# A change to a kernel

A Trainium2 kernel in raw Bass. Each change is traced through the code before it is run; then its result is given, and at the end why.

## The inputs

From the reference program:

~~~python
D_MODEL = 1024
BATCH = 1
SEQ = 256
DEPTH = 2
MOBA_HEADS = 8
HEAD_DIM = D_MODEL // MOBA_HEADS
ROT_DIM = HEAD_DIM // 4
ROPE_THETA = 500000.0
MOBA_BLOCK = 256
MOBA_TOPK = 3
MOBA_Q_CHUNK = 32
DSA_HEADS = 8
DSA_KV_HEADS = 2
DSA_TOPK_MAX = 256
DSA_Q_CHUNK = 128
IDX_HEADS = 8
IDX_DIM = 64
IDX_ROT_DIM = IDX_DIM // 4
D_FF = -(-8 * D_MODEL // (3 * 256)) * 256
MOBA_W = MOBA_HEADS * HEAD_DIM
DSA_QW = DSA_HEADS * HEAD_DIM
DSA_KVW = DSA_KV_HEADS * HEAD_DIM
IDX_QW = IDX_HEADS * IDX_DIM
IN_SIZES = (MOBA_W, MOBA_W, MOBA_W, DSA_QW, DSA_KVW, DSA_KVW, IDX_QW, IDX_DIM, IDX_HEADS, D_MODEL, D_MODEL)
N_IN = 3 * MOBA_W + DSA_QW + 2 * DSA_KVW + IDX_QW + IDX_DIM + IDX_HEADS + 2 * D_MODEL
N_MOD = 6
NORM_EPS = 1e-6
NEG_INF = -1e30
kernel_name = "hybrid_moba_dsa_gated_block"
_drawn_inputs = setup_inputs
def setup_inputs(seed: int = 0) -> dict:
    key = jax.random.key(seed)
    ks = jax.random.split(key, 16)
    f32 = jnp.float32
    x = jax.random.normal(ks[0], (BATCH, SEQ, D_MODEL), f32)
    c = jax.random.normal(ks[1], (BATCH, D_MODEL), f32)
    offset = jax.random.randint(ks[2], (BATCH, 1), 0, 4096, dtype=jnp.int32)
    positions = (offset + jnp.arange(SEQ, dtype=jnp.int32)[None, :]).astype(jnp.int32)
    def nrm(k, shape, fan_in):
        return jax.random.normal(k, shape, f32) * (fan_in ** -0.5)
    def gain(k):
        return 1.0 + 0.05 * jax.random.normal(k, (DEPTH, D_MODEL), f32)
    return {
        "x": x,
        "c": c,
        "positions": positions,
        "w_ada": nrm(ks[3], (DEPTH, D_MODEL, N_MOD * D_MODEL), D_MODEL),
        "b_ada": 0.01 * jax.random.normal(ks[4], (DEPTH, N_MOD * D_MODEL), f32),
        "g_pre_mix": gain(ks[5]),
        "g_post_mix": gain(ks[6]),
        "w_in": nrm(ks[7], (DEPTH, D_MODEL, N_IN), D_MODEL),
        "w_out": nrm(ks[8], (DEPTH, D_MODEL, D_MODEL), D_MODEL),
        "g_pre_ffn": gain(ks[9]),
        "g_post_ffn": gain(ks[10]),
        "w_gate": nrm(ks[11], (DEPTH, D_MODEL, D_FF), D_MODEL),
        "w_up": nrm(ks[12], (DEPTH, D_MODEL, D_FF), D_MODEL),
        "w_down": nrm(ks[13], (DEPTH, D_FF, D_MODEL), D_FF),
    }
def setup_inputs(seed=0):
    import zlib
    import numpy as np
    out = dict(_drawn_inputs(seed))
    spreads = {}
    factors = {}
    for name, (base, spread) in spreads.items():
        noise = np.random.default_rng([zlib.crc32(name.encode()), seed]).standard_normal(out[name].shape)
        drawn = base * np.exp(spread * noise) if base else spread * noise
        out[name] = __import__('jax').numpy.asarray(drawn.astype(out[name].dtype))
    for name, factor in factors.items():
        out[name] = (out[name] * factor).astype(out[name].dtype)
    return out
~~~

## The kernel

This version passes the check below. Parts that the changes do not touch are left out, as marked.

~~~python
from contextlib import ExitStack
import numpy as np
import concourse.bass as bass
from concourse import mybir
P = 128
D = 1024
SEQ = 256
DEPTH = 2
TT = SEQ // P
KT = D // P
DH = 128
HALF = DH // 4 // 2
IH, IDH = 8, 64
IHALF = IDH // 4 // 2
# ... lines 15 to 20 left out
SCALE = DH ** -0.5
KV_HEADS = 2
# ... lines 23 to 29 stand in the diff
UNITS = FFN_UNIT + 3 * N_FF
RAW, RING = 3, 5
PIECE = 1024
PARTS = 6
ADA_RING = 2
START = 2 * KT
# ... lines 36 to 42 left out
SH1, SC1, GT1, SH2, SC2, GT2 = range(6)
# ... lines 44 to 49 left out
def two_pi_parts():
    rest, parts = 2 * np.pi, []
    for low in (9, 21, 33, 45):
        part = np.floor(rest * 2.0 ** low) / 2.0 ** low
# ... lines 54 to 58 left out
ROUND = 1.5 * 2.0 ** 23
# ... lines 60 to 75 stand in the diff
            return ctx.enter_context(nc.sbuf_tensor(name, shape, dt))
        def sem(name):
            return ctx.enter_context(nc.semaphore(name))
        ps = ctx.enter_context(nc.psum_tensor("ps", [P, 8, 512], F32))
        QKT, SCO, PTB, OUT = 4, 5, 6, 7
        raw = sb("raw", [P, RAW, UNIT])
        w_hi = sb("w_hi", [P, RING, UNIT], F32R)
        w_lo = sb("w_lo", [P, RING, UNIT], F32R)
        ada = sb("ada", [P, ADA_RING, PIECE])
        x = sb("x", [P, TT, D])
        t_hi = sb("t_hi", [P, KT, SEQ], F32R)
        t_lo = sb("t_lo", [P, KT, SEQ], F32R)
        mixed = sb("mixed", [P, TT, D])
        scale_t = sb("scale_t", [P, D])
# ... lines 90 to 95 stand in the diff
        kiw = sb("kiw", [P, TT, SMALL])
        kid = sb("kid", [P, TT, 2, IDH])
        kiT = sb("kiT", [P, SEQ])
        region = sb("region", [P, 4 * SEQ])
        qiT = region[:, :].rearrange("p (b n) -> p b n", b=4)
        sx = region[:, 0:3 * P]
# ... lines 102 to 107 stand in the diff
        ffn_s = relu[:, :, 0:256]
        score = sb("score", [P, 3 * P])
        keep = sb("keep", [P, 3 * P])
# ... lines 111 to 116 left out
        causal = const[:, P:4 * P]
        inv_freq = const[:, 4 * P:4 * P + HALF]
        ones = sb("ones", [P, P])
        pos = sb("pos", [P, TT], I32)
        cT = sb("cT", [P, KT])
        cs = sb("cs", [P, KT])
# ... lines 123 to 129 left out
        gtmp = kiT[:, :].rearrange("p (t n) -> p t n", t=TT)
        max8 = sb("max8", [P, 2, 8])
        ssq = sb("ssq", [P, TT])
        rstd = sb("rstd", [P, TT])
# ... lines 134 to 138 left out
        s_const = sem("const_landed")
# ... lines 140 to 152 stand in the diff
        s_pool = sem("pool_chain")
# ... lines 154 to 170 left out
        s_gated = sem("head_gated")
# ... lines 172 to 175 left out
        s_adause = sem("ada_used")
# ... lines 177 to 182 stand in the diff
        s_qT = sem("qk_turned")
        s_logit = sem("index_logits")
        s_sco = sem("scores")
        s_prT = sem("prob_turned")
        s_av = sem("head_out")
        s_turn = sem("act_turned")
# ... lines 189 to 198 stand in the diff
            if n < START - ADA_RING:
                return start_at[n], s_pro[n - ADA_RING], 16
            return ada[:, n % ADA_RING, :], s_ada[n % ADA_RING], 16 * (2 + (n - START + ADA_RING) // ADA_RING)
        def mm_no(c, t):
# ... lines 203 to 214 stand in the diff
        def wait_multiplied(eng, U):
            l, u = U // UNITS, U % UNITS
            if u in used_units:
                eng.wait_ge(s_used, l * N_USED + used_units.index(u) + 1)
# ... lines 219 to 229 left out
        def _(sp):
            pieces = [0]
            def load_unit(l, u):
                U = l * UNITS + u
                if U >= DEPTH * UNITS:
                    return
                if U >= RAW:
# ... lines 237 to 277 stand in the diff
            sp.wait_ge(s_out, 16 * TT)
        @block.gpsimd
        def _(pool):
            links = [0]
            def link(ins):
# ... lines 283 to 299 stand in the diff
                if i in (0, 2):
# ... lines 301 to 303 left out
            def inverse_rms(n):
# ... lines 305 to 311 left out
                for step in range(NEWTON):
                    link(nc.gpsimd.tensor_scalar(e, y, u, y, ALU.mult, ALU.mult))
                    ins = nc.gpsimd.tensor_scalar(y, e, 1.5, y, ALU.subtract, ALU.mult)
# ... lines 315 to 322 stand in the diff
            th, turns, r, quarter, high, low, part = (ang[:, i] for i in range(7))
            for t in range(TT):
                ins = nc.gpsimd.tensor_scalar(th[:, t, :], inv_freq, posf[:, t:t + 1], None, ALU.mult)
# ... lines 326 to 344 left out
            for w, c_t, s_t, step in ((HALF, cos_t, sin_t, 1), (IHALF, icos_t, isin_t, HALF // IHALF)):
                for i in range(2):
                    nc.gpsimd.tensor_copy(c_t[:, :, i * w:(i + 1) * w], cosine[:, :, ::step])
# ... lines 348 to 383 stand in the diff
            def split_hi(l, u):
                U = l * UNITS + u
                if U >= DEPTH * UNITS:
                    return
                n = KT * SMALL if U % UNITS == 0 else UNIT
                act.wait_ge(s_raw[U % RAW], 16 * (U // RAW + 1))
                if U >= RING:
                    wait_multiplied(act, U - RING)
                nc.scalar.activation(w_hi[:, U % RING, 0:n], raw[:, U % RAW, 0:n], ACT.Copy).then_inc(s_hi, 1)
            def copy_chunk(l, c, t):
                act.wait_ge(s_mm, l * N_MM + mm_no(c, t))
                src = ps[:, (c % 2) + 2 * t, :]
                if c == 0:
                    nc.scalar.activation(kiw[:, t, :], src[:, 0:SMALL], ACT.Copy).then_inc(s_pj, 1)
                    return
                dst = pj[:, c % 3, t, :]
                if c == 1:
                    act.wait_ge(s_turn, l * N_TURN + turn_no("h1", 3))
                elif c == 4:
                    act.wait_ge(s_iT, l * 3 + 3)
# ... lines 404 to 410 stand in the diff
                    nc.scalar.activation(dst[:, 0:256], src[:, 0:256], ACT.Copy)
                    nc.scalar.activation(vb[:, t, :], src[:, 256:512], ACT.Copy).then_inc(s_pj, 1)
                elif not is_pair(c):
                    nc.scalar.activation(dst[:, 0:384], src[:, 0:384], ACT.Copy)
                    nc.scalar.activation(dst[:, 384:512], src[:, 384:512], ACT.Tanh, scale=0.5).then_inc(s_pj, 1)
# ... lines 416 to 420 left out
            def softmax_exp(l, v):
# ... lines 422 to 425 left out
                if n > 1:
                    act.wait_ge(s_gated, n - 1)
# ... lines 428 to 431 left out
            def copy_probT(l, v):
                act.wait_ge(s_prT, l * HEADS + v + 1)
                if v:
                    act.wait_ge(s_av, l * HEADS + v)
                else:
                    act.wait_ge(s_iacc, 4 * l + 4)
                nc.scalar.activation(probT, ps[:, PTB, 0:3 * P], ACT.Copy).then_inc(s_pT, 1)
            def copy_qkT(l, c):
                act.wait_ge(s_qT, l * N_QT + c - 1)
# ... lines 441 to 448 stand in the diff
                nc.scalar.activation(kiT[:, :], ps[:, OUT, 0:SEQ], ACT.Copy).then_inc(s_iqk, 1)
                for i, bank in enumerate((QKT, PTB)):
                    act.wait_ge(s_iT, l * 3 + 2 + i)
                    nc.scalar.activation(region[:, 512 * i:512 * i + 512], ps[:, bank, :], ACT.Copy).then_inc(s_iqk, 1)
# ... lines 453 to 459 left out
            def act_hi(l, kind, i, dst, src):
                act.wait_ge(s_turn, l * N_TURN + turn_no(kind, i))
                nc.scalar.activation(dst, src, ACT.Copy).then_inc(s_act_hi, 1)
# ... lines 463 to 471 left out
            def sum_squares(n, t, src):
# ... lines 473 to 476 left out
                dst = junk if n >= 2 else ps[:, 0:2, :].rearrange("p b n -> p (b n)")
# ... lines 478 to 498 left out
            for l in range(DEPTH):
# ... lines 500 to 538 left out
                for j in range(N_FF):
# ... lines 540 to 543 left out
                    for t in range(TT):
# ... lines 545 to 548 left out
                        nc.scalar.activation(ffn_s[:, t, :], ps[:, QKT + t, 0:256], ACT.Silu).then_inc(s_silu, 1)
# ... lines 550 to 555 left out
        def _(dve):
# ... lines 557 to 561 left out
            def split_lo(l, u):
                U = l * UNITS + u
                if U >= DEPTH * UNITS:
                    return
                n = KT * SMALL if U % UNITS == 0 else UNIT
                dve.wait_ge(s_hi, U + 1)
# ... lines 568 to 599 stand in the diff
                a = rope_a[:, 0:TT * heads * width].rearrange("p (t h w) -> p t h w", t=TT, h=heads)
# ... lines 601 to 615 left out
                dve.wait_ge(s_roped, done)
            def rope(l, c):
                done = l * N_ROPE + c + 1
# ... lines 619 to 621 left out
                if c == 0:
# ... lines 623 to 625 left out
                    src = kiw[:, :, 0:2 * IHALF].rearrange("p t (h w) -> p t h w", h=1)
                    dst = [(kid[:, t, :, 0:IHALF], kid[:, t, :, IHALF:2 * IHALF]) for t in range(TT)]
# ... lines 628 to 637 left out
                rotate(v[:, :, :, 0:2 * HALF],
                       [(v[:, t, :, 0:HALF], v[:, t, :, HALF:2 * HALF]) for t in range(TT)],
                       2, 2 * HALF, cos_t, sin_t, done)
            def mask_scores(l, v):
                n = l * HEADS + v
# ... lines 643 to 667 stand in the diff
                dve.wait_ge(s_gated, l * HEADS + v + 1)
# ... lines 669 to 680 left out
            def take_top(last):
                for t, cols in enumerate((slice(0, P), slice(P, 3 * P))):
                    ins = nc.vector.max(max8[:, t, :], score[:, cols])
                link(ins)
                for t, cols in enumerate((slice(0, P), slice(P, 3 * P))):
                    ins = nc.vector.match_replace(score[:, cols], max8[:, t, :], score[:, cols], TAKEN)
                link(ins)
                if last:
                    link(nc.vector.tensor_scalar(keep[:, :], score[:, :], 0.5 * TAKEN, NEG, ALU.is_gt, ALU.mult))
                    link(nc.vector.tensor_tensor(keep[:, :], keep[:, :], causal, ALU.add))
            def act_lo(l, kind, i, dst, src, hi):
                dve.wait_ge(s_act_hi, l * N_TURN + turn_no(kind, i))
                nc.vector.tensor_tensor(dst, src, hi.bitcast(F32), ALU.subtract).then_inc(s_act_lo, 1)
            def h_lo(l, kind, t):
                for i in range(2):
                    at = (slice(None), slice(4 * i, 4 * i + 4), slice(t * P, (t + 1) * P))
                    act_lo(l, kind, 2 * t + i, t_lo[at], ps[:, PTB + i, :].rearrange("p (k n) -> p k n", k=4), t_hi[at])
# ... lines 698 to 703 left out
            def scaled(t):
                nc.vector.tensor_tensor(hbuf[:, t, :], x[:, t, :], scale_t[:, :], ALU.mult).then_inc(s_dve, 1)
                links[0] += 1
                made[t] = links[0]
            def normed(n, t):
                dve.wait_ge(s_rstd, n + 1)
# ... lines 710 to 717 stand in the diff
                dve.wait_ge(s_sq, n + 1)
                nc.vector.tensor_tensor(hbuf[:, t, :], ps[:, 2 * t:2 * t + 2, :].rearrange("p b n -> p (b n)"),
                                        gate_t[:, :], ALU.mult).then_inc(s_dve, 1)
                links[0] += 1
                made[t] = links[0]
            def added(l, mid, n, t):
                dve.wait_ge(s_rstd, n + 1)
                dve.wait_ge(s_dve, made[t])
                nc.vector.scalar_tensor_tensor(out=x[:, t, :], in0=hbuf[:, t, :], scalar=rstd[:, t:t + 1],
# ... lines 727 to 773 stand in the diff
                    if s >= N_CHUNK:
                        mix_lo(l, s - N_CHUNK)
# ... lines 776 to 781 left out
                    if is_head(s - 3):
                        gate_head(l, s - 3, 0)
# ... lines 784 to 806 stand in the diff
                    if j:
# ... lines 808 to 810 left out
                    for t in range(TT):
                        dve.wait_ge(s_silu, 2 * (l * N_FF + j) + t + 1)
                        if j:
                            dve.wait_ge(s_turn, l * N_TURN + turn_no("m", 2 * (j - 1) + t))
# ... lines 815 to 829 stand in the diff
        def _(pe):
            def product(dst, hi, lo, w_h, w_l, first, last):
# ... lines 832 to 834 left out
            def project(l, c, t):
                units = chunk_units(c)
                cols = SMALL if c == 0 else 512
                bank = (c % 2) + 2 * t
                if c < 2:
# ... lines 840 to 846 stand in the diff
                    pe.wait_ge(s_pj, l * N_MM + mm_no(c - 2, t))
                per = KT // len(units)
                for k in range(KT):
                    if c == 0 and k % 4 == 0:
                        pe.wait_ge(s_act_lo, l * N_TURN + turn_no("h1", 2 * t + k // 4))
# ... lines 852 to 877 left out
            def turn_h(l, kind, t):
                for i in range(2):
                    pe.wait_ge(s_h, 8 * l + (0 if kind == "h1" else 4) + 2 * t + i + 1)
                    if t:
                        pe.wait_ge(s_act_lo, l * N_TURN + turn_no(kind, i))
# ... lines 883 to 908 left out
                ins.then_inc(s_logit, 1)
# ... lines 910 to 923 stand in the diff
                n = l * HEADS + v
# ... lines 925 to 930 left out
            def weigh_values(l, c, b):
                v = vhead(c, b)
                n = l * HEADS + v
# ... lines 934 to 954 stand in the diff
                    pe.wait_ge(s_act_lo, l * N_TURN + turn_no("mix", i - 1))
                turn(ps[:, QKT, :],
                     [mixed[:, t, (2 * i + k) * P:(2 * i + k + 1) * P] for k in range(2) for t in range(TT)], s_turn)
            def out_unit(l, i, t):
                pe.wait_ge(s_act_lo, l * N_TURN + turn_no("mix", i))
                if i == 0:
                    pe.wait_ge(s_pj, l * N_MM + mm_no(N_CHUNK - 1, t))
                down(l, OUT_UNIT + i, t, m_hi[:, i % 2], m_lo[:, i % 2], i == 0, i == KT // 2 - 1)
            def up(l, j, t):
# ... lines 964 to 966 left out
                for k in range(KT):
                    if j == 0 and k % 4 == 0:
                        pe.wait_ge(s_act_lo, l * N_TURN + turn_no("h2", 2 * t + k // 4))
# ... lines 970 to 978 left out
            def turn_m(l, j, t):
                pe.wait_ge(s_m, 2 * (l * N_FF + j) + t + 1)
                pe.wait_ge(s_act_lo, l * N_TURN + (turn_no("m", 2 * (j - 1) + t) if j else turn_no("h2", 2 + t)))
                turn(ps[:, PTB + t, :], [ffn_m[:, t, k * P:(k + 1) * P] for k in range(2)], s_turn)
            def down_chunk(l, j, t):
                pe.wait_ge(s_act_lo, l * N_TURN + turn_no("m", 2 * j + 1))
# ... lines 985 to 997 stand in the diff
                project(l, 1, 0)
                turn_h(l, "h1", 1)
# ... lines 1000 to 1052 left out
def laid_out(x, c, positions, w_ada, b_ada, g_pre_mix, g_post_mix, w_in, w_out, g_pre_ffn, g_post_ffn,
# ... lines 1054 to 1056 left out
    sizes = (D, D, D, D, KV_HEADS * DH, KV_HEADS * DH, IH * IDH, IDH, IH, D, D)
# ... lines 1058 to 1065 stand in the diff
            k = rows.shape[0] // P
# ... lines 1067 to 1105 left out
~~~

## The check

Each version is built for the chip and then run in the instruction-level simulator with its race detector on. The run must end, and the outputs must be finite and agree with the reference within bounds. A version can fail by a data race, a semaphore race, a deadlock, NaN or inf, wrong values, a read of memory that it has not written, or a refusal by the build. The simulator fills memory that was never written with NaN and refuses most reads of bytes that still belong to an earlier tile.

## Change 1, to the kernel above

~~~diff
--- before.py
+++ after.py
@@ -23,7 +23,9 @@
 UNIT = 2048
 SMALL = IDH + IH
 N_CHUNK = 15
-MOBA0, DSA0 = 3, 11
+FIRST_HEAD = 3
+HEAD_CHUNKS = ([(False, h) for h in range(4)] + [(True, 0), (False, 4), (True, 2), (False, 5)]
+               + [(True, 4), (False, 6), (True, 6), (False, 7)])
 N_FF = FF // 256
 OUT_UNIT = 1 + 2 * (N_CHUNK - 1)
 FFN_UNIT = OUT_UNIT + KT // 2
@@ -60,16 +62,21 @@
 PI_IN = 3.1415925
 SPLITS = {2: [u + RING for u in (0, 1, 2)]} | {s: [u + RING for u in chunk_units(s - 1)] for s in range(3, N_CHUNK + 1)} \
     | {N_CHUNK + 1: [OUT_UNIT + RING], N_CHUNK + 2: [OUT_UNIT + 1 + RING]}
-MIX_PARTS = (GT1, SC2, SH2)
-MIX_PIECES = {1: (3, 0), 2: (1, 2), 3: (1, 1)} | {s: (1, 1) for s in (5, 6, 7, 8, 10, 11, 12, 13)}
-MIX_TABLES = (4, 9)
-FFN_PARTS = (GT2, SC1, SH1)
-FFN_PIECES = {j: 4 for j in (0, 1, 3, 4, 6, 7)}
-FFN_TABLES = (2, 5)
+MADE = [(0, SC1), (0, SH1)] + [p for l in range(DEPTH) for p in (
+    (l, GT1), (l, SC2), (l, SH2), (l, GT2), (l + 1, SC1), (l + 1, SH1))][:PARTS * DEPTH - 2]
+MIX_PIECES = {1: (3, 0)} | {s: (1, 1) for s in (2, 3, 4)} | {s: (1, 0) for s in (5, 6, 7, 8)} \
+    | {s: (1, 1) for s in range(9, 14)} | {14: (1, 0)}
+MIX_TABLES = (5, 11)
+TOP_STEPS = range(5, 9)
+def ffn_pieces(l):
+    if l + 1 < DEPTH:
+        return (3, 2, 3, 2, 3, 2, 3, 2, 2, 2, 0), (4, 8)
+    return (1, 1, 1, 1, 1, 1, 1, 1, 0, 0, 0), (9,)
 def up_splits(j):
     ahead = [OUT_UNIT + 2 + RING, OUT_UNIT + 3 + RING] if j == 0 else [down_unit(j - 2) + RING] if j > 1 else []
     return ahead, [up_unit(j) + RING, up_unit(j) + 1 + RING]
-HEADS = 16
+ATTENDED = [(dsa, h + b) for dsa, h in HEAD_CHUNKS for b in range(1 + dsa)]
+HEADS = len(ATTENDED)
 def hybrid_decoder_trunk(nc, x_in, c_in, pos_in, const_in, w_ada, b_ada, gains, w_stream, out):
     with ExitStack() as ctx:
         def sb(name, shape, dt=F32):
@@ -90,6 +97,7 @@
         shift_t = sb("shift_t", [P, D])
         gate_t = sb("gate_t", [P, D])
         acc = sb("acc", [P, D])
+        tables = (gate_t, scale_t, shift_t)
         pj = sb("pj", [P, 3, TT, 512])
         hbuf = pj[:, :, :, :].rearrange("p b t n -> p b (t n)")
         junk = hbuf[:, 2, :]
@@ -102,6 +110,7 @@
         prob = region[:, 3 * P:6 * P]
         qkT = sb("qkT", [P, 512])
         kbT = sb("kbT", [P, 512])
+        wide_c = (qkT, kbT)
         vb = sb("vb", [P, TT, 256])
         relu = sb("relu", [P, 2, 3 * P])
         probT = relu[:, 0, :]
@@ -140,13 +149,14 @@
         s_x = sem("x_landed")
         s_raw = [sem(f"raw_landed{i}") for i in range(RAW)]
         s_ada = [sem(f"ada_landed{i}") for i in range(ADA_RING)]
-        s_bias = sem("bias_landed")
-        s_bias1 = sem("bias1_landed")
+        s_bias = [sem(f"bias_landed{i}") for i in range(3)]
+        s_bias0 = [sem(f"first_bias_landed{i}") for i in range(2)]
         s_gain0 = sem("first_gain_landed")
         s_gain = sem("gain_landed")
         s_pro = [sem(f"start_piece_landed{i}") for i in range(PRO_OTHER)]
         s_out = sem("out_stored")
-        s_zero = sem("acc_zeroed")
+        s_zero = sem("sum_zeroed")
+        s_shift = sem("shift_table")
         s_reduced = sem("modulation_reduced")
         s_ang = sem("angles")
         s_rope_t = sem("rotary_tables")
@@ -177,6 +187,7 @@
         s_table = sem("table_made")
         s_dve = sem("dve_chain")
         s_ones = sem("ones_set")
+        s_wide = sem("wide_c_made")
         s_mm = sem("projected")
         s_used = sem("unit_used")
         s_iT = sem("index_turned")
@@ -189,10 +200,11 @@
         s_y = sem("sublayer_out")
         s_up = sem("up_projected")
         s_adasum = sem("modulation_summed")
+        s_fed = sem("shift_piece_used")
         N_MM, N_ROPE, N_QT, N_TURN = 2 * N_CHUNK, N_CHUNK, N_CHUNK - 2, 12 + 2 * N_FF
-        start_at = ([ada[:, i, :] for i in range(ADA_RING)]
-                    + [raw[:, i // 2, (i % 2) * PIECE:(i % 2 + 1) * PIECE] for i in range(2 * RAW)]
-                    + [mixed[:, t, :] for t in range(TT)] + [hbuf[:, i, :] for i in range(3)] + [region[:, :]])
+        start_at = ([ada[:, i, :] for i in range(ADA_RING)] + [mixed[:, t, :] for t in range(TT)]
+                    + [hbuf[:, i, :] for i in range(3)] + [region[:, :]]
+                    + [raw[:, i // 2, (i % 2) * PIECE:(i % 2 + 1) * PIECE] for i in range(2 * RAW)])
         def piece_at(n):
             if n < ADA_RING:
                 return start_at[n], s_ada[n], 16
@@ -203,12 +215,15 @@
             return 2 * t + c + 1 if c < 2 else 2 * c + t + 1
         def turn_no(kind, i):
             return {"h1": 0, "mix": 4, "h2": 8, "m": 12}[kind] + i + 1
+        def is_head(c):
+            return FIRST_HEAD <= c < N_CHUNK
+        def is_pair(c):
+            return is_head(c) and HEAD_CHUNKS[c - FIRST_HEAD][0]
         def vhead(c, b=0):
-            return c - MOBA0 if c < DSA0 else 8 + 2 * (c - DSA0) + b
-        def is_head(c):
-            return MOBA0 <= c < N_CHUNK
-        def is_pair(c):
-            return DSA0 <= c < N_CHUNK
+            dsa, h = HEAD_CHUNKS[c - FIRST_HEAD]
+            return ATTENDED.index((dsa, h + b))
+        def last_head(c):
+            return vhead(c, 1 if is_pair(c) else 0)
         used_units = ([chunk_units(c)[0] for c in range(1, N_CHUNK)] + [OUT_UNIT + i for i in range(KT // 2 - 1)]
                       + sorted([up_unit(j) for j in range(N_FF)] + [down_unit(j) for j in range(N_FF - 1)]))
         N_USED = len(used_units)
@@ -237,41 +252,48 @@
                     sp.wait_ge(s_lo, U - RAW + 1)
                 n = KT * SMALL if U % UNITS == 0 else UNIT
                 sp.dma_start(raw[:, U % RAW, 0:n], w_stream[U // UNITS, U % UNITS, :, 0:n]).then_inc(s_raw[U % RAW], 16)
-            def load_pieces(l, part, count):
+            def load_pieces(count):
                 for _ in range(count):
                     n = pieces[0]
+                    l, part = MADE[n // KT]
                     dst, landed, _ = piece_at(n)
-                    if n >= START - ADA_RING:
-                        sp.wait_ge(s_adause, n - START + ADA_RING + 1 if n < START else n - ADA_RING + 1)
+                    if n >= START + ADA_RING:
+                        sp.wait_ge(s_adause, n - KT - ADA_RING + 1)
+                    elif n >= START:
+                        sp.wait_ge(s_fed, n - KT - ADA_RING + 1)
+                    elif n >= START - ADA_RING:
+                        sp.wait_ge(s_adause, n - START + ADA_RING + 1)
                     k = n % KT
                     sp.dma_start(dst, w_ada[l, k * P:(k + 1) * P, part * D:(part + 1) * D]).then_inc(landed, 16)
                     pieces[0] += 1
             sp.dma_start(cT[:], c_in).then_inc(s_c, 16)
-            load_pieces(0, SC1, KT)
+            load_pieces(2)
             sp.dma_start(const[:], const_in).then_inc(s_const, 16)
             sp.dma_start(pos[:], pos_in).then_inc(s_const, 16)
+            load_pieces(KT - 2)
             sp.dma_start(x[:, :, :], x_in).then_inc(s_x, 16)
-            load_pieces(0, SH1, KT)
+            load_pieces(KT)
             for u in range(RAW):
-                sp.wait_ge(s_adause, ADA_RING + 2 * u + 2)
+                sp.wait_ge(s_fed, 2 * u + 2)
                 load_unit(0, u)
             for l in range(DEPTH):
                 for u in range(RAW, RING):
                     load_unit(l, u)
-                load_pieces(l, MIX_PARTS[0], sum(MIX_PIECES[1]))
+                load_pieces(sum(MIX_PIECES[1]))
                 for s in range(2, N_CHUNK + 3):
                     for half in range(2):
                         for u in SPLITS[s][:-1] if half == 0 else SPLITS[s][-1:]:
                             load_unit(l, u)
                         if s in MIX_PIECES:
-                            load_pieces(l, MIX_PARTS[(s > 4) + (s > 9)], MIX_PIECES[s][half])
+                            load_pieces(MIX_PIECES[s][half])
                 for j in range(N_FF):
                     ahead, behind = up_splits(j)
-                    for u in ahead + behind:
+                    many = ffn_pieces(l)[0][j]
+                    for u in ahead + behind[:1]:
                         load_unit(l, u)
-                    i = (j > 2) + (j > 5)
-                    if j in FFN_PIECES and (i == 0 or l + 1 < DEPTH):
-                        load_pieces(l + (i > 0), FFN_PARTS[i], FFN_PIECES[j])
+                    load_pieces(min(many, 1))
+                    load_unit(l, behind[1])
+                    load_pieces(max(many - 1, 0))
             for t in range(TT):
                 sp.wait_ge(s_xup, 4 * (DEPTH - 1) + 3 + t)
                 sp.dma_start(out[t], x[:, t, :]).then_inc(s_out, 16)
@@ -283,17 +305,23 @@
                 ins.then_inc(s_pool, 1)
                 links[0] += 1
                 pool.wait_ge(s_pool, links[0])
-            def seed(buf, n, l, part):
+            zeroed = [0]
+            def seed(buf, l, part, landed):
                 nc.gpsimd.memset(buf[:, :], 0.0).then_inc(s_zero, 1)
-                pool.wait_ge(s_zero, n + 1)
-                pool.dma_start(buf[0:1, :], b_ada[l:l + 1, part * D:(part + 1) * D]).then_inc(s_bias1 if n == 1 else s_bias, 16)
-            def reduce(n, table):
-                pool.wait_ge(s_adause, KT * (n + 1))
-                nc.gpsimd.partition_all_reduce(table[:, :], acc[:, :], P, bass.bass_isa.ReduceOp.add).then_inc(s_reduced, 1)
+                zeroed[0] += 1
+                pool.wait_ge(s_zero, zeroed[0])
+                pool.dma_start(buf[0:1, :], b_ada[l:l + 1, part * D:(part + 1) * D]).then_inc(landed, 16)
+            def reduce(n, i):
+                pool.wait_ge(s_adause, KT * n)
+                nc.gpsimd.partition_all_reduce(acc[:, :], tables[i][:, :], P, bass.bass_isa.ReduceOp.add).then_inc(s_reduced, 1)
                 pool.wait_ge(s_reduced, n - 1)
-            def gain(n, l, which):
-                pool.dma_start(acc[:, :], gains[which, l:l + 1, :].broadcast_to([P, D])).then_inc(s_gain, 16)
-                pool.wait_ge(s_table, n)
+            def finish(n, i, l, which):
+                reduce(n, i)
+                pool.dma_start(tables[i][:, :], gains[which, l:l + 1, :].broadcast_to([P, D])).then_inc(s_gain, 16)
+            def finish_shift(n, done):
+                reduce(n, 2)
+                nc.gpsimd.tensor_copy(shift_t[:, :], acc[:, :]).then_inc(s_shift, 1)
+                pool.wait_ge(s_shift, done)
             def wait_norm_used(eng, n):
                 t = n % 2
                 l, i = (n - 2) // 8, (n - 2) % 8 // 2
@@ -315,8 +343,8 @@
                     if step < NEWTON - 1:
                         link(ins)
                 ins.then_inc(s_rstd, 1)
-            seed(acc, 0, 0, SC1)
-            seed(gate_t, 1, 0, SH1)
+            seed(acc, 0, SC1, s_bias0[0])
+            seed(gate_t, 0, SH1, s_bias0[1])
             pool.dma_start(scale_t[:, :], gains[0, 0:1, :].broadcast_to([P, D])).then_inc(s_gain0, 16)
             pool.wait_ge(s_const, 32)
             link(nc.gpsimd.tensor_copy(posf[:, :], pos[:, :]))
@@ -348,36 +376,36 @@
                 nc.gpsimd.tensor_copy(s_t[:, :, 0:w], sine[:, :, ::step])
                 ins = nc.gpsimd.tensor_scalar(s_t[:, :, w:], sine[:, :, ::step], -1.0, None, ALU.mult)
             ins.then_inc(s_rope_t, 1)
-            pool.wait_ge(s_table, 2)
+            pool.wait_ge(s_adasum, 3)
             for l in range(DEPTH):
                 n = 2 + l * PARTS
-                seed(acc, n, l, GT1)
                 if l:
                     pool.wait_ge(s_xup, 4 * l)
-                else:
-                    pool.wait_ge(s_table, 4)
-                reduce(n, gate_t)
-                gain(4 + 4 * l + 1, l, 1)
-                seed(acc, n + 1, l, SC2)
+                seed(gate_t, l, GT1, s_bias[0])
                 pool.wait_ge(s_h, 8 * l + 4)
-                reduce(n + 1, scale_t)
-                gain(4 + 4 * l + 2, l, 2)
-                seed(acc, n + 2, l, SH2)
-                reduce(n + 2, shift_t)
+                seed(scale_t, l, SC2, s_bias[1])
+                seed(shift_t, l, SH2, s_bias[2])
+                finish(n, 0, l, 1)
+                pool.wait_ge(s_table, 2 + 4 * l + 1)
+                finish(n + 1, 1, l, 2)
+                pool.wait_ge(s_table, 2 + 4 * l + 2)
+                finish_shift(n + 2, 2 * l + 1)
                 for i in range(4):
                     inverse_rms(2 + 8 * l + i)
-                seed(acc, n + 3, l, GT2)
+                more = l + 1 < DEPTH
                 pool.wait_ge(s_xup, 4 * l + 2)
-                reduce(n + 3, gate_t)
-                gain(4 + 4 * l + 3, l, 3)
-                if l + 1 < DEPTH:
-                    seed(acc, n + 4, l + 1, SC1)
+                seed(gate_t, l, GT2, s_bias[0])
+                if more:
                     pool.wait_ge(s_h, 8 * l + 8)
-                    reduce(n + 4, scale_t)
-                    gain(4 + 4 * l + 4, l + 1, 0)
-                    seed(acc, n + 5, l + 1, SH1)
-                    reduce(n + 5, shift_t)
-                for i in range(4 if l + 1 < DEPTH else 2):
+                    seed(scale_t, l + 1, SC1, s_bias[1])
+                    seed(shift_t, l + 1, SH1, s_bias[2])
+                finish(n + 3, 0, l, 3)
+                if more:
+                    pool.wait_ge(s_table, 2 + 4 * l + 3)
+                    finish(n + 4, 1, l + 1, 0)
+                    pool.wait_ge(s_table, 2 + 4 * l + 4)
+                    finish_shift(n + 5, 2 * l + 2)
+                for i in range(4 if more else 2):
                     inverse_rms(6 + 8 * l + i)
         @block.scalar
         def _(act):
@@ -404,7 +432,7 @@
                 elif c == 5:
                     act.wait_ge(s_qT, l * N_QT + 1)
                 elif c > 5:
-                    act.wait_ge(s_gated, l * HEADS + vhead(c - 3, 1 if is_pair(c - 3) else 0) + 1)
+                    act.wait_ge(s_gated, l * HEADS + last_head(c - 3) + 1)
                 if c == 1:
                     nc.scalar.activation(dst, src, ACT.Copy).then_inc(s_pj, 1)
                 elif c == 2:
@@ -441,8 +469,8 @@
                 if c == 2:
                     nc.scalar.activation(kbT[:, :], ps[:, QKT, :], ACT.Copy).then_inc(s_qkT, 1)
                     return
-                if c > MOBA0:
-                    act.wait_ge(s_sco, l * HEADS + vhead(c - 1, 1 if is_pair(c - 1) else 0) + 1)
+                if c > FIRST_HEAD:
+                    act.wait_ge(s_sco, l * HEADS + last_head(c - 1) + 1)
                 nc.scalar.activation(qkT[:, :], ps[:, QKT, :], ACT.Copy).then_inc(s_qkT, 1)
             def copy_index(l):
                 act.wait_ge(s_iT, l * 3 + 1)
@@ -568,32 +596,30 @@
                 nc.vector.tensor_tensor(w_lo[:, U % RING, 0:n], raw[:, U % RAW, 0:n],
                                         w_hi[:, U % RING, 0:n].bitcast(F32), ALU.subtract).then_inc(s_lo, 1)
             pieces = [0]
-            def add_pieces(many, buf):
+            def add_pieces(many):
                 for _ in range(many):
-                    n = pieces[0]
-                    k = n % KT
+                    m = pieces[0]
+                    n = m if m < KT else m + KT
+                    k, part = n % KT, n // KT
+                    buf = tables[(part - 2) % 3] if part else acc
                     if k == 0:
-                        part = n // KT
-                        dve.wait_ge(s_bias1 if part == 1 else s_bias, 16 * max(part, 1))
+                        dve.wait_ge(s_bias[(part - 2) % 3] if part else s_bias0[0], 16 * ((part - 2) // 3 + 1) if part else 16)
                     src, landed, count = piece_at(n)
                     dve.wait_ge(landed, count)
-                    if n:
-                        dve.wait_ge(s_adause, n)
+                    if m:
+                        dve.wait_ge(s_adause, m)
                     nc.vector.scalar_tensor_tensor(out=buf[:, :], in0=src, scalar=cs[:, k:k + 1],
                                                    in1=buf[:, :], op0=ALU.mult, op1=ALU.add).then_inc(s_adause, 1)
                     pieces[0] += 1
-            def first_table(n, half):
+            def first_scale(half):
                 cols = slice(512 * half, 512 * half + 512)
-                dve.wait_ge(s_adasum, 2 * n + half + 1)
-                if n == 0:
-                    dve.wait_ge(s_gain0, 16)
-                    nc.vector.scalar_tensor_tensor(out=scale_t[:, cols], in0=ps[:, PTB + half, :], scalar=1.0,
-                                                   in1=scale_t[:, cols], op0=ALU.add, op1=ALU.mult).then_inc(s_table, 1)
-                else:
-                    nc.vector.tensor_copy(shift_t[:, cols], ps[:, QKT + half, :]).then_inc(s_table, 1)
-            def make_table(n, table, extra):
+                dve.wait_ge(s_adasum, half + 1)
+                nc.vector.scalar_tensor_tensor(out=scale_t[:, cols], in0=ps[:, PTB + half, :], scalar=1.0,
+                                               in1=scale_t[:, cols], op0=ALU.add, op1=ALU.mult).then_inc(s_table, 1)
+            def make_table(n):
+                table, extra = ((gate_t, 0.0), (scale_t, 1.0))[(n - 1) % 2]
                 dve.wait_ge(s_gain, 16 * n)
-                nc.vector.scalar_tensor_tensor(out=table[:, :], in0=table[:, :], scalar=extra, in1=acc[:, :],
+                nc.vector.scalar_tensor_tensor(out=table[:, :], in0=acc[:, :], scalar=extra, in1=table[:, :],
                                                op0=ALU.add, op1=ALU.mult).then_inc(s_table, 1)
             def rotate(src, dst, heads, width, cos, sin, done):
                 half = width // 2
@@ -643,25 +669,27 @@
                 dve.wait_ge(s_sco, n + 1)
                 if n:
                     dve.wait_ge(s_exp, n)
-                m = causal if v < 8 else keep
+                m = keep if ATTENDED[v][0] else causal
                 for t, cols in enumerate((slice(0, P), slice(P, 3 * P))):
                     ins = nc.vector.tensor_tensor_reduce(sx[:, cols], ps[:, SCO, cols], m[:, cols], -SCALE, 3e38,
                                                          ALU.add, ALU.min, nmax[:, v % 2, t:t + 1])
                 ins.then_inc(s_ttr, 1)
             def gate_head(l, c, b):
                 v = vhead(c, b)
-                gates = pj[:, c % 3, :, (384 if v < 8 else 128 + 256 * b):][:, :, 0:P]
+                dsa, h = ATTENDED[v]
+                merge = any(other == h for _, other in ATTENDED[:v])
+                gates = pj[:, c % 3, :, (128 + 256 * b if dsa else 384):][:, :, 0:P]
                 dve.wait_ge(s_exp, l * HEADS + v + 1)
                 nc.vector.reciprocal(rinv[:, :], rsum[:, v % 2, :])
                 link(nc.vector.tensor_scalar(gates, gates, 0.5, 0.5, ALU.mult, ALU.add))
                 dve.wait_ge(s_av, l * HEADS + v + 1)
-                cols = slice((v % 8) * DH, (v % 8 + 1) * DH)
+                cols = slice(h * DH, (h + 1) * DH)
                 for t in range(TT):
-                    dst = mixed[:, t, cols] if v < 8 else gtmp[:, t, :]
+                    dst = gtmp[:, t, :] if merge else mixed[:, t, cols]
                     ins = nc.vector.scalar_tensor_tensor(out=dst, in0=ps[:, OUT, t * P:(t + 1) * P],
                                                          scalar=rinv[:, t:t + 1], in1=gates[:, t, :],
                                                          op0=ALU.mult, op1=ALU.mult)
-                if v >= 8:
+                if merge:
                     link(ins)
                     ins = nc.vector.tensor_tensor(mixed[:, :, cols], mixed[:, :, cols], gtmp, ALU.add)
                 ins.then_inc(s_gated, 1)
@@ -710,8 +738,9 @@
                 dve.wait_ge(s_dve, made[t])
                 for i in range(2):
                     cols = slice(512 * i, 512 * i + 512)
+                    shift = shift_t[:, cols] if n > 1 else ps[:, QKT + i, :]
                     ins = nc.vector.scalar_tensor_tensor(out=hbuf[:, t, cols], in0=hbuf[:, t, cols],
-                                                         scalar=rstd[:, t:t + 1], in1=shift_t[:, cols],
+                                                         scalar=rstd[:, t:t + 1], in1=shift,
                                                          op0=ALU.mult, op1=ALU.add)
                     ins.then_inc(s_h, 1)
             def gated(l, mid, n, t):
@@ -727,47 +756,50 @@
                                                in1=x[:, t, :], op0=ALU.mult, op1=ALU.add).then_inc(s_xup, 1)
                 dve.wait_ge(s_xup, 4 * l + (0 if mid else 2) + t + 1)
             made = [0, 0]
-            def pre_norm(l, kind, n, splits=()):
-                normed(n, 0)
-                normed(n + 1, 1)
-                h_lo(l, kind, 0)
-                for u in splits:
-                    split_lo(l, u)
-                h_lo(l, kind, 1)
             def border(l, mid):
                 n = 2 + 8 * l + (0 if mid else 4)
                 more = mid or l + 1 < DEPTH
                 gated(l, mid, n, 0)
-                gated(l, mid, n + 1, 1)
                 added(l, mid, n, 0)
                 if more:
-                    if mid:
-                        dve.wait_ge(s_table, 4 + 4 * l + 2)
+                    dve.wait_ge(s_table, 2 + 4 * l + (2 if mid else 4))
                     scaled(0)
+                gated(l, mid, n + 1, 1)
                 added(l, mid, n + 1, 1)
                 if more:
+                    dve.wait_ge(s_shift, 2 * l + (1 if mid else 2))
+                    normed(n + 2, 0)
                     scaled(1)
-                    dve.wait_ge(s_reduced, 6 * l + (3 if mid else 6))
-                    pre_norm(l if mid else l + 1, "h2" if mid else "h1", n + 2)
+                    to, kind = (l, "h2") if mid else (l + 1, "h1")
+                    h_lo(to, kind, 0)
+                    normed(n + 3, 1)
+                    h_lo(to, kind, 1)
             nc.vector.memset(ones[:, :], 1.0).then_inc(s_ones, 1)
+            dve.wait_ge(s_ones, 1)
             dve.wait_ge(s_cs, 1)
-            add_pieces(KT, acc)
+            for k in range(KT):
+                ins = nc.vector.tensor_scalar(wide_c[k // 4][:, (k % 4) * P:(k % 4 + 1) * P], ones[:, :],
+                                              cs[:, k:k + 1], None, ALU.mult)
+            ins.then_inc(s_wide, 1)
+            add_pieces(KT)
+            dve.wait_ge(s_gain0, 16)
             for half in range(2):
-                first_table(0, half)
-            add_pieces(KT // 2, gate_t)
+                first_scale(half)
             dve.wait_ge(s_x, 16)
             dve.wait_ge(s_table, 2)
-            add_pieces(KT // 2, gate_t)
             for t in range(TT):
                 scaled(t)
-            for half in range(2):
-                first_table(1, half)
-            dve.wait_ge(s_table, 4)
-            pre_norm(0, "h1", 0, range(RAW))
+            dve.wait_ge(s_adasum, 3)
+            for t in range(TT):
+                normed(t, t)
+            h_lo(0, "h1", 0)
+            for u in range(RAW):
+                split_lo(0, u)
+            h_lo(0, "h1", 1)
             for l in range(DEPTH):
                 for u in range(RAW, RING):
                     split_lo(l, u)
-                add_pieces(sum(MIX_PIECES[1]), acc)
+                add_pieces(sum(MIX_PIECES[1]))
                 for s in range(2, N_CHUNK + 3):
                     if is_head(s - 2):
                         mask_scores(l, vhead(s - 2))
@@ -784,23 +816,24 @@
                     for u in SPLITS[s][:-1]:
                         split_lo(l, u)
                     if s in MIX_PIECES:
-                        add_pieces(MIX_PIECES[s][0], acc)
+                        add_pieces(MIX_PIECES[s][0])
+                    if s in TOP_STEPS:
+                        take_top(False)
                     if is_pair(s - 3):
                         gate_head(l, s - 3, 1)
                     if is_pair(s - 2):
                         mask_scores(l, vhead(s - 2, 1))
                     if s in (3, 4):
                         add_index(l, 2 * (s - 3) + 1)
-                    if 5 <= s <= 12:
-                        take_top(s == 12)
+                    if s in TOP_STEPS:
+                        take_top(s == TOP_STEPS[-1])
                     if s == N_CHUNK + 2:
                         mix_lo(l, 3)
                     split_lo(l, SPLITS[s][-1])
                     if s in MIX_PIECES:
-                        add_pieces(MIX_PIECES[s][1], acc)
+                        add_pieces(MIX_PIECES[s][1])
                     if s in MIX_TABLES:
-                        i = MIX_TABLES.index(s)
-                        make_table(4 * l + i + 1, (gate_t, scale_t)[i], (0.0, 1.0)[i])
+                        make_table(4 * l + MIX_TABLES.index(s) + 1)
                 border(l, True)
                 for j in range(N_FF):
                     ahead, behind = up_splits(j)
@@ -815,15 +848,13 @@
                         nc.vector.tensor_tensor(ffn_m[:, t, :], ffn_s[:, t, :], ps[:, QKT + t, 256:512],
                                                 ALU.mult).then_inc(s_m, 1)
                     m_lo_split(l, j, 0)
-                    for u in behind:
-                        split_lo(l, u)
-                    i = (j > 2) + (j > 5)
-                    if j in FFN_PIECES and (i == 0 or l + 1 < DEPTH):
-                        add_pieces(FFN_PIECES[j], acc)
-                    if j in FFN_TABLES:
-                        i = FFN_TABLES.index(j)
-                        if i == 0 or l + 1 < DEPTH:
-                            make_table(4 * l + 3 + i, (gate_t, scale_t)[i], (0.0, 1.0)[i])
+                    many = ffn_pieces(l)[0][j]
+                    split_lo(l, behind[0])
+                    add_pieces(min(many, 1))
+                    split_lo(l, behind[1])
+                    add_pieces(max(many - 1, 0))
+                    if j in ffn_pieces(l)[1]:
+                        make_table(4 * l + 3 + ffn_pieces(l)[1].index(j))
                 m_lo_split(l, N_FF - 1, 1)
                 border(l, False)
         @block.tensor
@@ -840,7 +871,7 @@
                     if l:
                         pe.wait_ge(s_xup, 4 * l - 1 + t)
                     else:
-                        pe.wait_ge(s_table, 4)
+                        pe.wait_ge(s_table, 2)
                 elif c == 2:
                     pe.wait_ge(s_pj, l * N_MM + 1 + 2 * t)
                 else:
@@ -910,14 +941,15 @@
             def scores(l, c, b):
                 v = vhead(c, b)
                 n = l * HEADS + v
+                dsa, h = ATTENDED[v]
                 pe.wait_ge(s_qkT, l * N_QT + c - 1)
                 if v == 0:
                     pe.wait_ge(s_relu, 4 * l + 4)
                 else:
                     pe.wait_ge(s_ttr, n)
                 q = qkT[:, 256 * b:256 * b + SEQ]
-                kv = (v - 8) // (8 // KV_HEADS)
-                k = qkT[:, SEQ:] if v < 8 else kbT[:, kv * SEQ:(kv + 1) * SEQ]
+                kv = h // (8 // KV_HEADS)
+                k = kbT[:, kv * SEQ:(kv + 1) * SEQ] if dsa else qkT[:, SEQ:]
                 nc.tensor.matmul(ps[:, SCO, 0:P], q[:, 0:P], k[:, 0:P], start=True, stop=True)
                 nc.tensor.matmul(ps[:, SCO, P:3 * P], q[:, P:SEQ], k, start=True, stop=True).then_inc(s_sco, 1)
             def turn_prob(l, v):
@@ -934,21 +966,35 @@
                 pe.wait_ge(s_pT, n + 1)
                 if n:
                     pe.wait_ge(s_gated, n)
-                if v < 8:
-                    val = pj[:, c % 3, :, 256:384]
-                else:
-                    kv = (v - 8) // (8 // KV_HEADS)
-                    val = vb[:, :, kv * DH:(kv + 1) * DH]
+                dsa, h = ATTENDED[v]
+                kv = h // (8 // KV_HEADS)
+                val = vb[:, :, kv * DH:(kv + 1) * DH] if dsa else pj[:, c % 3, :, 256:384]
                 nc.tensor.matmul(ps[:, OUT, 0:P], probT[:, 0:P], val[:, 0, :], start=True, stop=True)
                 nc.tensor.matmul(ps[:, OUT, P:2 * P], probT[:, P:2 * P], val[:, 0, :], start=True, stop=False)
                 nc.tensor.matmul(ps[:, OUT, P:2 * P], probT[:, 2 * P:3 * P], val[:, 1, :],
                                  start=False, stop=True).then_inc(s_av, 1)
-            def sum_modulation(n, half, bank, buf):
-                pe.wait_ge(s_adause, KT * (n + 1))
-                nc.tensor.matmul(ps[:, bank, :], ones[:, :], buf[:, 512 * half:512 * half + 512],
-                                 start=True, stop=True).then_inc(s_adasum, 1)
+            def first_modulation():
+                pe.wait_ge(s_wide, 1)
+                for k in range(KT):
+                    n = KT + k
+                    src, landed, count = piece_at(n)
+                    if k == 1:
+                        pe.wait_ge(s_adause, KT)
+                        for half in range(2):
+                            nc.tensor.matmul(ps[:, PTB + half, :], ones[:, :], acc[:, 512 * half:512 * half + 512],
+                                             start=True, stop=True).then_inc(s_adasum, 1)
+                    pe.wait_ge(landed, count)
+                    for half in range(2):
+                        ins = nc.tensor.matmul(ps[:, QKT + half, :], wide_c[k // 4][:, (k % 4) * P:(k % 4 + 1) * P],
+                                               src[:, 512 * half:512 * half + 512], start=k == 0, stop=False)
+                    ins.then_inc(s_fed, 1)
+                pe.wait_ge(s_bias0[1], 16)
+                for half in range(2):
+                    ins = nc.tensor.matmul(ps[:, QKT + half, :], ones[:, :], gate_t[:, 512 * half:512 * half + 512],
+                                           start=False, stop=True)
+                ins.then_inc(s_adasum, 1)
             def turn_mixed(l, i):
-                pe.wait_ge(s_gated, l * HEADS + 8 + 2 * i + 2)
+                pe.wait_ge(s_gated, l * HEADS + 1 + max(v for v, (_, h) in enumerate(ATTENDED) if h // 2 == i))
                 if i < 2:
                     pe.wait_ge(s_qkT, l * N_QT + N_QT - 1 + i)
                 if i:
@@ -985,13 +1031,8 @@
                 if j == 0:
                     pe.wait_ge(s_xup, 4 * l + 1 + t)
                 down(l, down_unit(j), t, m_hi[:, j % 2], m_lo[:, j % 2], j == 0, j == N_FF - 1)
-            pe.wait_ge(s_ones, 1)
-            for half in range(2):
-                sum_modulation(0, half, PTB + half, acc)
-            for half in range(2):
-                sum_modulation(1, half, QKT + half, gate_t)
+            first_modulation()
             pe.wait_ge(s_const, 32)
-            pe.wait_ge(s_table, 4)
             for l in range(DEPTH):
                 turn_h(l, "h1", 0)
                 project(l, 0, 0)
@@ -1058,8 +1099,8 @@
     qa, ka, va, qb, kb, vb, qi, ki, wi, ga, gb, end = np.concatenate([[0], np.cumsum(sizes)])
     head = lambda base, h: list(range(base + h * DH, base + (h + 1) * DH))
     chunks = [list(range(ki, wi + IH)), list(range(qi, qi + IH * IDH)), list(range(kb, kb + 512))]
-    chunks += [head(qa, h) + head(ka, h) + head(va, h) + head(ga, h) for h in range(8)]
-    chunks += [head(qb, h) + head(gb, h) + head(qb, h + 1) + head(gb, h + 1) for h in range(0, 8, 2)]
+    chunks += [head(qb, h) + head(gb, h) + head(qb, h + 1) + head(gb, h + 1) if dsa
+               else head(qa, h) + head(ka, h) + head(va, h) + head(ga, h) for dsa, h in HEAD_CHUNKS]
     stream = np.zeros((DEPTH, UNITS, P, UNIT), np.float32)
     for l in range(DEPTH):
         def put(u, rows):
~~~

### Trace

1. Hunks in order.
- Constants: `HEAD_CHUNKS` interleaves MoBA heads and DSA pairs, and `MADE` lists modulation parts. Piece schedules, table steps and `TOP_STEPS` change.
- `tables`, `wide_c` alias existing SBUF. Semaphores `s_bias[3]`, `s_bias0[2]`, `s_shift`, `s_wide`, `s_fed` appear.
- `start_at` is reordered. `vhead`, `is_pair`, `last_head` use the list.
- SP: piece waits split between `s_adause` and `s_fed`.
- Pool: bias seeds go into the tables, the reduction goes into `acc`, and the gain goes into the table. `finish_shift` copies.
- ACT: `last_head` waits.
- DVE: `add_pieces` picks its buffer; `first_scale`, `make_table`, merge rule, border order, `wide_c`, and two `take_top` per step.
- PE: `first_modulation` puts the shift in banks 4 and 5. `turn_mixed` waits and `s_table` 2 change.
- Host: chunk columns follow `HEAD_CHUNKS`.

2. Head order. Chunks 3..6 are MoBA 0..3 (v0..3), 7 is the pair 0,1 (v4,5), 8 MoBA 4 (v6), 9 pair 2,3 (v7,8), 10 MoBA 5 (v9), 11 pair 4,5 (v10,11), 12 MoBA 6 (v12), 13 pair 6,7 (v13,14), 14 MoBA 7 (v15). `HEADS` stays 16. Host columns use the same list, and gate offsets 128+256b or 384 match them.

3. Is `keep` ready for v4? Its mask is at s=9. `take_top` runs twice at s=5..8, eight rounds as before, with `last` at the second call of s=8. Scores are complete after `add_index(l, 3)` at s=4. The half-0 piece at s=5 waits `s_adause` on a piece issued after that add, so the first `max` has a wait behind it. Links separate max, replace and the next round.

4. Merge. v14 is DSA head 7, the first of its head, so it writes `mixed`; v15 adds. All others come in the expected order: v6, v9 and v12 write, v10, v11 and v13 merge. Could v15 read `mixed` before v14 lands? `weigh_values` waits `s_gated` >= 15, and DVE then waits `s_av` >= 16, so it is ordered. `gtmp` aliases `kiT`, whose index reads end several steps before s=10.

5. `turn_mixed` bounds: i=0 max v 5, wait 6; i=1 v 8, 9; i=2 v 11, 12; i=3 v 15, 16. `mix_lo` 0,1,2 sit at s=15,16,17 before that step's gates. Gates up to chunk 11 finish at s=14, so counts 6, 9 and 12 exist. `mix_lo(l, 3)` follows the last gate.

6. Does pair then MoBA deadlock? At s=10 DVE masks v6 (needs exp v5), then gates v4, v5. Exp v5 needs `s_gated` >= 4, which v3 gave at s=9 before mask v5. Exp v6 needs 5, met by gate v4. `copy_chunk` 10 waits for `last_head(7)`=5, count 6, given at s=10. The PE step loop is left out; its pair followed by pair case already carries these waits.

7. Pieces on SP. Slots: n=0,1 ada; 2,3 mixed; 4..6 hbuf; 7 region; 8..13 raw; 14,15 ada. n=14,15 wait `s_adause` 1,2. n=16,17 wait `s_fed` 7,8, exactly the use of 14,15. n=18 waits `s_adause` 9, and piece 16 is m=8. Raw unit u waits `s_fed` 2u+2, covering pieces 8+2u and 9+2u. `MADE` has 2+10=12 parts, 96 pieces.

8. Piece totals. Mix: 3+6+4+10+1=24. The gate part ends at cumulative 9 in s=4, table at 5. Scale ends at 17 in s=10, table at 11. FFN of layer 0: 24, with 13 by j=4 and 18 by j=6, tables at 4 and 8. Last layer: 8 by j=7, table at 9. 16+24+24+24+8=96. SP and DVE interleave units and pieces identically, so waits point only backward.

9. Pool counts. `reduce` waits KT*n: n=2 gives 16, reached after m=15; n=7 gives 56; n=8 gives 64; n=11 gives 88=11*8. `s_reduced` n-1 is 1 at n=2 and 7 at n=8, matching the running count. The gain DMA over `tables[i]` follows that wait. `acc` is overwritten only after `s_table` 2+4l+1, then +2, and after `s_shift`. `make_table` waits `s_gain` 16*n, with the prior gain consumed each time. At n=2, `s_adasum` 3 covers the PE reads of `acc` and `gate_t`.

10. Seeds over live tables? gate: `s_xup` 4l or 4l+2, after both `gated`. scale and shift: `s_h` 8l+4 or 8l+8, after scaled and normed. DVE waits `s_bias[(part-2)%3]` at 16*((part-2)//3+1): part 8 waits 48 on slot 0. Seeds of slot 0 at that moment are GT1, GT2, GT1: three, 48. Slots 1 and 2 count alike. No seed sits behind a reduction needing its own pieces.

11. `first_modulation`. `wide_c` holds cs columns broadcast, so each matmul gives sum over p of cs*w on every row; ones times the seeded `gate_t` adds the bias once. Banks 4,5 open with k==0 and close with bias; the scale sum is in 6,7. Reads wait `s_wide`, `landed`, `s_adause` 8 and `s_bias0[1]`. Operands are SBUF fp32. `normed` reads `ps[:, QKT + i, :]` as its one PSUM operand.

12. Project's wait fell from `s_table` 4 to 2. ACT's `sum_squares` for n<2 writes banks 0,1. Can PE write bank 0 while n=1 is running? `project(0,0,0)` also waits `s_act_lo` for h1, produced by `h_lo` after both `normed`, the second of which waited `s_rstd` 2. The line closes it. Later writes to bank 4 are behind the index turns, and so behind `s_act_lo` too. ACT copies into qkT/kbT follow PE turns issued after these matmuls.

13. Border. gated 0, added 0, scaled 0, gated 1: project or down at t=0 may start at `s_xup` from tile 0, but use banks 0,1; tile 1 keeps 2,3 until its own count. `normed(n+2, 0)` needs made[0], set. `h_lo` 0 precedes `normed(n+3, 1)`: PE turns for t=0 need only `s_h` of tile 0, so there is no cycle with either ACT order. `s_shift` 2l+1 and 2l+2 match the copies.

14. `wait_norm_used` body, pair rotary code and the PE step loop are left out, and `s_h`, `s_xup` keep their order. No SBUF was added; the extra semaphores are few beside the 256 the Trainium skill's overview states for a core.

15. No fault survives. The riskiest new access is PE's write to banks 0,1 after the weaker `s_table` wait, closed by the `s_act_lo` wait in `project`. The next is reuse of `acc`, closed by the `s_table` and `s_shift` waits. The forecast is a pass, with residual risk in the unseen PE loop.

Verdict before the run: it passes the check (chance of passing: 85 in 100).

### Result

The version passed the check.

## Why change 1 passed

A near version deadlocked:

~~~text
DeadlockException: Deadlock detected!
simulate(): machine quiescent with 15 timeline(s) still parked — deadlock:
  Core 0: ACT waits for PE, PE waits for DVE, DVE waits for ACT.
  Core 0: ACT is stuck at I-951 (Activation, kernel.py:490): act_turned (Sem169) is 2 and must be >= 3. PE I-4191 (Matmult, kernel.py:907) would add 1, but comes 54 instructions after I-4133, where PE is stuck; 65 m
~~~

From that version to this one:

~~~diff
--- before.py
+++ after.py
@@ -872,5 +872,5 @@
                         pe.wait_ge(s_xup, 4 * l - 1 + t)
                     else:
-                        pe.wait_ge(s_table, 4)
+                        pe.wait_ge(s_table, 2)
                 elif c == 2:
                     pe.wait_ge(s_pj, l * N_MM + 1 + 2 * t)
@@ -1100,6 +1100,6 @@
     head = lambda base, h: list(range(base + h * DH, base + (h + 1) * DH))
     chunks = [list(range(ki, wi + IH)), list(range(qi, qi + IH * IDH)), list(range(kb, kb + 512))]
-    chunks += [head(qa, h) + head(ka, h) + head(va, h) + head(ga, h) for h in range(8)]
-    chunks += [head(qb, h) + head(gb, h) + head(qb, h + 1) + head(gb, h + 1) for h in range(0, 8, 2)]
+    chunks += [head(qb, h) + head(gb, h) + head(qb, h + 1) + head(gb, h + 1) if dsa
+               else head(qa, h) + head(ka, h) + head(va, h) + head(ga, h) for dsa, h in HEAD_CHUNKS]
     stream = np.zeros((DEPTH, UNITS, P, UNIT), np.float32)
     for l in range(DEPTH):
~~~

The easiest place to break is the first projection of layer 0. The change replaces `first_table`, which ran for two tables and two halves (4 increments of `s_table`), with `first_scale`, which runs for two halves (2 increments). The shift now stays in PSUM and `normed` reads it as `ps[:, QKT + i, :]`. The next increment of `s_table` is `make_table` at s=5, far behind this projection. So `pe.wait_ge(s_table, 2)` is the highest count PE can ask for there.

The near version kept `pe.wait_ge(s_table, 4)` in `project`. Its message shows the ring: ACT needs `act_turned` 3, the first turn of `turn_h(l, "h1", 1)`, which PE issues after it leaves the projection. PE waits for DVE. DVE waits for ACT, likely on `s_act_hi` in `h_lo(0, "h1", 1)`. The message does not name PE's semaphore, but the wait is the only differing device line. The rule comes from the code and the message: a wait must be met by increments that do not themselves need the waiter.

The lower count loses no bank order. `project` with c == 0 also waits `s_act_lo`, and `h_lo` follows both `normed` calls, hence `s_rstd` 2, after `sum_squares` left banks 0 and 1.

The near version also packed chunks in the old head order while the kernel used `HEAD_CHUNKS`. That would likely give wrong values (not run, since it stopped first).

On a chip. No chip run of this version is shown, and a pass in the simulator leaves that open.

The trace in hindsight. The forecast was right. Step 12 came closest: it took the fall of the wait "from `s_table` 4 to 2" only as a bank question and closed that correctly. It did not count the increments, so it missed that 4 could not be reached. Steps 2, 5, 7, 9 and 10 recount correctly.

Step 8 is loose: "The gate part ends at cumulative 9 in s=4" should be 8, with 9 the total after s=4; "Scale ends at 17 in s=10" should be 16, with 17 the total after s=10. Both tables still come after their pieces.

Steps 6 and 14 left the PE step loop and `wait_norm_used` open, and step 12's remark on later bank 4 writes rests partly on omitted lines. The pass settles these for the simulated run only.

To carry over. When a change removes increments from a start-up phase, recount every wait on that semaphore against what can be reached before the waiter moves, then check what ordering the lowered wait used to give.
